# A change to a kernel

A Trainium2 kernel in raw Bass. Each change is traced through the code before it is run; then its result is given, and at the end why.

## The inputs

From the reference program:

~~~python
D_MODEL = 1024
BATCH = 1
SEQ = 2048
DEPTH = 1
DEC_BATCH = 8
DEC_SEQ = 8
PAST_LEN = 16384
PAGE_SIZE = 128
N_MIXERS = 2
SSM_WIDTH = D_MODEL // 2
SSM_GROUP = 16
SSM_GROUPS = SSM_WIDTH // SSM_GROUP
SSM_STATE = 64
SGU_WIDTH = D_MODEL
SGU_HEADS = 8
SGU_HEAD_DIM = SGU_WIDTH // SGU_HEADS
CHUNK = 128
N_EXPERT_GROUPS = 4
EXPERTS_PER_GROUP = 4
N_EXPERTS = N_EXPERT_GROUPS * EXPERTS_PER_GROUP
TOP_K = 2
D_EXPERT = D_MODEL // 4
EPS = 1e-6
kernel_name = "hybrid_s5_sgu_hmoe_step"
_drawn_inputs = setup_inputs
def setup_inputs(seed: int = 0) -> dict:
    key = jax.random.key(seed)
    ks = jax.random.split(key, 32)
    f32 = jnp.float32
    n = jnp.arange(SSM_STATE, dtype=f32)
    return {
        "x_prompt": _normal(ks[0], (BATCH, SEQ, D_MODEL), 1.0),
        "x_sample": _normal(ks[1], (DEC_BATCH, DEC_SEQ, D_MODEL), 1.0),
        "state_ssm_re": _normal(ks[2], (DEC_BATCH, SSM_GROUPS, SSM_STATE), 0.1),
        "state_ssm_im": _normal(ks[3], (DEC_BATCH, SSM_GROUPS, SSM_STATE), 0.1),
        "norm_mix": 1.0 + _normal(ks[4], (DEPTH, D_MODEL), 0.05),
        "norm_ffn": 1.0 + _normal(ks[5], (DEPTH, D_MODEL), 0.05),
        "norm_final": 1.0 + _normal(ks[6], (D_MODEL,), 0.05),
        "ssm_w_in": _normal(ks[7], (D_MODEL, SSM_WIDTH), D_MODEL ** -0.5),
        "ssm_lambda_re": -0.5 + _normal(ks[8], (SSM_GROUPS, SSM_STATE), 0.01),
        "ssm_lambda_im": math.pi * n[None, :] + _normal(ks[9], (SSM_GROUPS, SSM_STATE), 0.01),
        "ssm_log_step": jax.random.uniform(ks[10], (SSM_GROUPS,), f32, math.log(1e-3), math.log(1e-1)),
        "ssm_b_re": _normal(ks[11], (SSM_GROUPS, SSM_STATE, SSM_GROUP), (2 * SSM_GROUP) ** -0.5),
        "ssm_b_im": _normal(ks[12], (SSM_GROUPS, SSM_STATE, SSM_GROUP), (2 * SSM_GROUP) ** -0.5),
        "ssm_c_re": _normal(ks[13], (SSM_GROUPS, SSM_GROUP, SSM_STATE), (2 * SSM_STATE) ** -0.5),
        "ssm_c_im": _normal(ks[14], (SSM_GROUPS, SSM_GROUP, SSM_STATE), (2 * SSM_STATE) ** -0.5),
        "ssm_d": 1.0 + _normal(ks[15], (SSM_GROUPS, SSM_GROUP), 0.1),
        "ssm_w_out": _normal(ks[16], (SSM_WIDTH, 2 * D_MODEL), SSM_WIDTH ** -0.5),
        "sgu_w_in": _normal(ks[17], (D_MODEL, 2 * SGU_WIDTH), D_MODEL ** -0.5),
        "sgu_norm_g": 1.0 + _normal(ks[18], (SGU_WIDTH,), 0.05),
        "sgu_norm_b": _normal(ks[19], (SGU_WIDTH,), 0.02),
        "sgu_w_s": _normal(ks[20], (SGU_HEADS, CHUNK, CHUNK), CHUNK ** -0.5),
        "sgu_b_s": 1.0 + _normal(ks[21], (SGU_HEADS, CHUNK), 0.1),
        "sgu_w_out": _normal(ks[22], (SGU_WIDTH, D_MODEL), SGU_WIDTH ** -0.5),
        "moe_router_group": _normal(ks[23], (DEPTH, D_MODEL, N_EXPERT_GROUPS), D_MODEL ** -0.5),
        "moe_router_expert": _normal(ks[24], (DEPTH, D_MODEL, N_EXPERTS), D_MODEL ** -0.5),
        "moe_w_gate": _normal(ks[25], (DEPTH, N_EXPERTS, D_MODEL, D_EXPERT), D_MODEL ** -0.5),
        "moe_w_up": _normal(ks[26], (DEPTH, N_EXPERTS, D_MODEL, D_EXPERT), D_MODEL ** -0.5),
        "moe_w_down": _normal(ks[27], (DEPTH, N_EXPERTS, D_EXPERT, D_MODEL), D_EXPERT ** -0.5),
    }
def setup_inputs(seed=0):
    import zlib
    import numpy as np
    out = dict(_drawn_inputs(seed))
    spreads = {}
    factors = {}
    for name, (base, spread) in spreads.items():
        noise = np.random.default_rng([zlib.crc32(name.encode()), seed]).standard_normal(out[name].shape)
        drawn = base * np.exp(spread * noise) if base else spread * noise
        out[name] = jnp.asarray(drawn.astype(out[name].dtype))
    for name, factor in factors.items():
        out[name] = (out[name] * factor).astype(out[name].dtype)
    return out
~~~

## The kernel

This version passes the check below. Parts that the changes do not touch are left out, as marked.

~~~python
from contextlib import ExitStack
import concourse.bass as bass
from concourse import mybir
F32 = mybir.dt.float32
I32 = mybir.dt.int32
U32 = mybir.dt.uint32
F32R = mybir.dt.float32r
ALU = mybir.AluOpType
ACT = mybir.ActivationFunctionType
AX = mybir.AxisListType.X
ds = bass.ds
P = 128
D = 1024
SEQ, DECB, DECS = 2048, 8, 8
L = 8
NCH = DECB + SEQ // L
NP_CH = SEQ // L
NT = NCH * L
KD = D // P
W = 512
G, GC, ST = 32, 16, 64
PR = G // 2
CB = W // P
TT = -(-NT // P)
TF = NT // P
LAST = NT - TF * P
NG, NEG, NE = 4, 4, 16
DE = 256
SLOTS = (2 * NT + NE * (P - 1)) // P
EPS = 1e-6
INV_2PI = 0.15915494309189535
ROUND = 12582912.0
PI_HI, PI_MID, PI_LO = 6.28125, 0.0019350051879882812, 3.0199159819e-07
PI_IN = 3.1415925
RSQRT_SEED = 1597463007.0
EW = KD * 2 * DE + (DE // P) * D
CUTS, UP_CUTS = 3, 2
CW = EW // CUTS
FULL = 2 * NT // P
C_EXP, C_AT, C_NEXT, C_USED = (i * SLOTS for i in range(4))
SKIP = 1
NF = 4
def hybrid_kernel(nc, x_rows, x_cols, s0, par, b_in, c_in, d_in, gmix, gffn, gfin, w_in, w_out, w_route,
                  w_gu, w_dn, y_out, st_out):
    uD = nc.dram_tensor("u_by_step", (L, P, CB, NCH), F32, kind="Internal").ap()
    yD = nc.dram_tensor("y_by_block", (CB, P, 8, NCH), F32, kind="Internal").ap()
    x2D = nc.dram_tensor("x_sums", (NT + P, D), F32, kind="Internal").ap()
    xnD = nc.dram_tensor("x_normed", (NT, D), F32, kind="Internal").ap()
    outer = ExitStack()
    with outer:
        scope = [outer]
        def sb(name, shape, dt=F32):
            return scope[0].enter_context(nc.sbuf_tensor(name, shape, dt))
        def sem(name):
            return outer.enter_context(nc.semaphore(name))
        def cut(ap, n):
            return ap[0:n]
        pbig = outer.enter_context(nc.psum_tensor("pbig", [P, 8, 512], F32))
# ... lines 59 to 71 left out
        scope[0] = umix
        U = sb("U", [P, G, NCH])
        FO = sb("FO", [P, 2, PR, DECB + 1])
        mix = ExitStack()
        scope[0] = mix
        PAR = sb("PAR", [P, 3, PR])
        s0_sb = sb("s0_sb", [P, 2, PR, DECB])
        BC = sb("BC", [P, 4, PR, GC])
# ... lines 80 to 82 left out
        PW = sb("PW", [P, 3, L + 1, PR])
        PH = sb("PH", [P, 2, 8, PR])
        tq = sb("tq", [P, 2, PR * 4])
        BB = sb("BB", [P, 2, PR, GC])
        WT = sb("WT", [P, 2, PR, NP_CH])
        E = sb("E", [P, 2, PR, L * GC])
        CL = sb("CL", [P, 2, PR, (L + 1) * GC])
        T = sb("T", [P, G, L * GC])
        F0 = sb("F0", [P, 2, PR, DECB])
        aonly = ExitStack()
        scope[0] = aonly
# ... lines 94 to 96 left out
        AN = uT[1][:, :, :].rearrange("p b k -> p (b k)")[:, 0:5 * 9 * PR].rearrange("p (f l r) -> p f l r", f=5, l=9)
# ... lines 98 to 105 left out
        scope[0] = bonly
# ... lines 107 to 109 left out
        ES = [sb(f"ES{b}", [P, 2, P]) for b in range(2)]
        NS = [sb(f"NS{b}", [P, 2, P]) for b in range(2)]
        TS = [sb(f"TS{b}", [P, 2, P]) for b in range(2)]
        MZ = [sb(f"MZ{b}", [P, 2, 2, P]) for b in range(2)]
# ... lines 114 to 118 left out
        scope[0] = cst
# ... lines 120 to 129 left out
        xnT = sb("xnT", [P, KD, P])
        ssq = sb("ssq", [P, TT])
        nv = sb("nv", [P, 8])
        nvi = sb("nvi", [P, 2], I32)
        cst.close()
        umix.close()
        dst = ExitStack()
        scope[0] = dst
        R3 = [sb(f"R3{i}", [P, TT, 4]) for i in range(10)]
        R1 = [sb(f"R1{i}", [P, TT]) for i in range(12)]
        L4 = sb("L4", [P, TT, NG, NEG])
        E1 = sb("E1", [P, TT, NG, NEG])
        E2 = sb("E2", [P, TT, NG, NEG])
        EE = sb("EE", [P, TT, NG, NEG])
# ... lines 144 to 149 left out
        tei = sb("tei", [P, 2, NE], I32)
        desc = sb("desc", [P, 4])
        iot = sb("iot", [P, P])
        tokid = sb("tokid", [P, TT])
        si = sb("si", [P, 2, 2, TT], I32)
        sf = sb("sf", [P, 2, 2, TT])
        oh_lo = [sb(f"oh_lo{b}", [P, P]) for b in range(4)]
        oh_hi = [sb(f"oh_hi{b}", [P, 2, SLOTS]) for b in range(4)]
        cw = sb("cw", [P, 2, TT])
        slot_i = sb("slot_i", [P, 2, TT], I32)
        vals = sb("vals", [P, 2, TT, 2])
        spare = sb("spare", [P, 1])
        rowf = sb("rowf", [P, 2, SLOTS])
        cmpe = sb("cmpe", [1, SLOTS, NE])
        eof = sb("eof", [1, 6, SLOTS])
        dst.close()
        est = ExitStack()
        scope[0] = est
        xg = [sb(f"xg{b}", [P, D]) for b in range(2)]
        xgH = [sb(f"xgH{b}", [P, KD, P], F32R) for b in range(2)]
        xgL = [sb(f"xgL{b}", [P, KD, P], F32R) for b in range(2)]
        sl = sb("sl", [P, DE])
        hh = [sb(f"hh{b}", [P, DE]) for b in range(2)]
        hTH = [sb(f"hTH{b}", [P, 2, P], F32R) for b in range(2)]
        hTL = [sb(f"hTL{b}", [P, 2, P], F32R) for b in range(2)]
        yo = [sb(f"yo{b}", [P, D]) for b in range(2)]
        wst = ExitStack()
        scope[0] = wst
        WR = sb("WR", [P, 2 * EW])
        WH = sb("WH", [P, 2 * EW], F32R)
        WL = sb("WL", [P, 2 * EW], F32R)
        wst.close()
        scope[0] = est
        fx = [sb(f"fx{b}", [P, D]) for b in range(NF)]
        fo = [sb(f"fo{b}", [P, D]) for b in range(NF)]
        fss = sb("fss", [P, NF])
        fnv = sb("fnv", [P, 2, NF])
        fj = sb("fj", [P, D])
        est.close()
# ... lines 189 to 195 left out
acc_done spare_set f_in0 f_in1 f_in2 f_in3 f_sq f_out f_st0 f_st1 f_st2 f_st3 dchf f_std""".split()
        S = {n: sem(n) for n in names}
        block = outer.enter_context(nc.Block())
        def steps(eng, n, step):
            step(0, 0)
            step(1, 1)
            with eng.Fori(1, n // 2) as i:
                step(2 * i, 0)
                step(2 * i + 1, 1)
        def early(t, n=2):
            return isinstance(t, int) and t < n
        def used(eng, t):
            return eng.value_load(ctrl[0:1, ds(C_AT + t, 1)], min_val=0, max_val=EW) != SKIP
        class Chain:
            def __init__(self, eng, s):
                self.eng, self.s, self.n = eng, s, 0
            def __call__(self, ins):
                self.n += 1
                ins.then_inc(self.s, 1)
                self.eng.wait_ge(self.s, self.n)
        @block.sync
        def _(sp):
# ... lines 218 to 226 left out
            for j in range(L):
                sp.wait_ge(S["u_evac"], CB * (j + 1))
                if j + 2 < L:
                    sp.wait_ge(S["sq_done"], j + 1)
# ... lines 231 to 236 left out
                if j >= L - 4:
# ... lines 238 to 240 left out
                    for i in range(L):
                        sp.dma_start(T[i * GC:(i + 1) * GC, n * 8:(n + 1) * 8, i * GC:L * GC],
                                     Kp[n % 2][:, :, 0:(L - i) * GC]).then_inc(S["t_in"], 16)
            sp.wait_ge(S["um_done"], CB * L)
            sp.wait_ge(S["tabs_ready"], 1)
            sp.wait_ge(S["t_in"], 16 * L * 4)
            sp.dma_start(w2[:, :, :], w_out).then_inc(S["wout_in"], 16)
            for cb in range(CB):
                sp.wait_ge(S["gelu_done"], 8 * (cb + 1))
                sp.dma_start(yD[cb], U[:, cb * 8:(cb + 1) * 8, :]).then_inc(S["y_stored"], 16)
                if cb == CB - 1:
                    sp.wait_ge(S["fo_done"], 2 * PR)
                    sp.wait_ge(S["y_done"], G)
                sp.wait_ge(S["y_stored"], 16 * (cb + 1))
                for g in range(8):
                    sp.dma_start(U[g * GC:(g + 1) * GC, cb * 8:(cb + 1) * 8, :],
                                 yD[cb].rearrange("(i c) g k -> g c i k", c=GC)[g]).then_inc(S["y_in"], 16)
            sp.dma_start(st_out, FO[:, :, :, :]).then_inc(S["st_stored"], 16)
            def c_load(t, b, rows=P):
                if not early(t):
                    sp.wait_ge(S["x2_done"], t - 1)
                sp.dma_start(cut(xr[b], rows)[:, :], x_rows[ds(t * P, rows), :]).then_inc(S[f"xr_in{b}"], 16)
            def c_store(t, b, rows=P):
                sp.wait_ge(S["x2_done"], t + 1)
                sp.dma_start(x2D[ds(t * P, rows), :], cut(x2[b], rows)[:, :]).then_inc(S[f"x2_st{b}"], 16)
                sp.wait_ge(S["xn_done"], t + 1)
                sp.dma_start(xnD[ds(t * P, rows), :], cut(xn[b], rows)[:, :]).then_inc(S[f"xn_st{b}"], 16)
# ... lines 268 to 277 left out
                c_store(2 * i + 1, 1)
                c_load(2 * i + 3, 1)
            c_store(TF - 2, 0)
            c_load(TF, 0, LAST)
            c_store(TF - 1, 1)
            c_store(TF, 0, LAST)
            sp.wait_ge(S["ctl_done"], 1)
            for e in range(NE):
                if e >= 1:
                    sp.wait_ge(S["wts"], 32 * e)
                if e >= 2:
                    sp.wait_ge(S["lo_split"], CUTS * (e - 1))
                at = e % 2 * EW
                sp.dma_start(WR[:, at:at + KD * 2 * DE], w_gu[e]).then_inc(S["wts"], 16)
                sp.dma_start(WR[:, at + KD * 2 * DE:at + EW], w_dn[e]).then_inc(S["wts"], 16)
            def f_load(t, b, rows=P):
                sp.dma_start(cut(fx[b], rows)[:, :], x2D[ds(t * P, rows), :]).then_inc(S[f"f_in{b}"], 16)
            def f_store(t, b, rows=P):
                sp.wait_ge(S["f_out"], t + 1)
                sp.dma_start(y_out[ds(t * P, rows), :], cut(fo[b], rows)[:, :]).then_inc(S[f"f_st{b}"], 16)
# ... lines 298 to 313 left out
        def _(pool):
# ... lines 315 to 325 left out
            def cmul(ore, oim, are, aim, bre, bim, ta, tb):
                ch(pool.tensor_tensor(ta, are, bre, ALU.mult))
                ch(pool.tensor_tensor(ore, aim, bim, ALU.mult))
                ch(pool.tensor_tensor(ore, ta, ore, ALU.subtract))
                ch(pool.tensor_tensor(ta, are, bim, ALU.mult))
                ch(pool.tensor_tensor(oim, aim, bre, ALU.mult))
                ch(pool.tensor_tensor(oim, ta, oim, ALU.add))
            m, hp = L + 1, PR // 2
            def v4(ap):
                return ap.rearrange("p r (d c) -> p r d c", c=GC)
            def over_c(ap, h):
                return ap[:, :, h].rearrange("p d r -> p r d").unsqueeze(3).to_broadcast([P, hp, m, GC])
            def over_d(ap, h):
                return ap[:, h, :].unsqueeze(2).to_broadcast([P, hp, m, GC])
            for h in (slice(0, hp), slice(hp, PR)):
# ... lines 341 to 372 left out
            pool.memset(p1[:, 0:1], 0.0).then_inc(S["tabs_ready"], 1)
            pool.wait_ge(S["um_done"], CB * L)
            pool.wait_ge(S["u_evac"], CB * L)
            pool.wait_ge(S["u_stored"], 16 * L)
            pool.wait_ge(S["t_in"], 16 * L * 4)
# ... lines 378 to 380 left out
            def b_copy_e(r, b):
                if not early(r):
                    pool.wait_ge(S["tr_done"], r - 1)
                pool.tensor_copy(ES[b][:, :, :], E[:, :, ds(r, 1), :].rearrange("p a o k -> p a (o k)")).then_inc(S["es_done"], 1)
            def b_copy(r, b):
                if not early(r):
                    pool.wait_ge(S["y_done"], 2 * r - 2)
                pool.tensor_copy(NS[b][:, :, :], CL[:, :, ds(r, 1), GC:(L + 1) * GC].rearrange("p a o k -> p a (o k)")).then_inc(S["cp_done"], 1)
                pool.tensor_copy(TS[b][:, :, :], T[:, ds(2 * r, 2), :]).then_inc(S["cp_done"], 1)
                pool.tensor_copy(Sp[b][:, :, 0:DECB], s0_sb[:, :, ds(r, 1), :].rearrange("p a o k -> p a (o k)")).then_inc(S["cp_done"], 1)
# ... lines 391 to 399 left out
            for b in range(2):
                b_copy(PR - 2 + b, b)
            pool.wait_ge(S["y_in"], 16 * CB * 8)
            yflat = U[:, :, :].rearrange("p (b i) k -> p b (i k)", b=CB)
            def c_copy(t, b, rows=P):
                if not early(t):
                    pool.wait_ge(S["ys_lo"], t - 1)
                pool.tensor_copy(ys[b][:, :, 0:rows], yflat[:, :, ds(t * P, rows)]).then_inc(S["ys_done"], 1)
# ... lines 408 to 412 left out
            for b in range(2):
                pool.wait_ge(S[f"xn_st{b}"], 16 * (TF // 2 + 1 - b))
                pool.wait_ge(S[f"x2_st{b}"], 16 * (TF // 2 + 1 - b))
            pool.iota(iot[:, :], [[1, P]], base=0, channel_multiplier=0, allow_small_or_imprecise_dtypes=True).then_inc(S["d_iota"], 1)
            pool.iota(tokid[:, :], [[P, TT]], base=1, channel_multiplier=1, allow_small_or_imprecise_dtypes=True).then_inc(S["d_iota"], 1)
            pool.iota(spare[:, :], [[0, 1]], base=NT + 1, channel_multiplier=1, allow_small_or_imprecise_dtypes=True).then_inc(S["d_iota"], 1)
            pool.iota(desc[:, :], [[-1, 4]], base=4, channel_multiplier=0, allow_small_or_imprecise_dtypes=True).then_inc(S["d_iota"], 1)
            pool.wait_ge(S["ctl_done"], 1)
            def gather(t):
                if t >= 2:
                    pool.wait_ge(S["xgt_done"], 2 * t - 2)
                pool.indirect_dma_start(xg[t % 2][:, :], None, xnD,
                                        bass.IndirectOffsetOnAxis(ap=token_of[:, t:t + 1], axis=0)).then_inc(S[f"gat{t % 2}"], 16)
            def scatter(t):
                pool.wait_ge(S["dn_evac"], t + 1)
                if t >= 1:
                    pool.wait_ge(S["acc_done"], 16 * t)
                pool.indirect_dma_start(x2D, bass.IndirectOffsetOnAxis(ap=sum_of[:, t:t + 1], axis=0), yo[t % 2][:, :], None,
                                        compute_op=ALU.add).then_inc(S["acc_done"], 16)
            def if_used(transfer, t):
                if t < FULL:
                    transfer(t)
                else:
                    with pool.If(used(pool, t)):
                        transfer(t)
# ... lines 438 to 444 left out
        def _(act):
# ... lines 446 to 453 left out
            def a_step(j, b):
                i = j // 2 if isinstance(j, int) else None
                act.wait_ge(S[f"x_in{b}"], 8 * (j - b) + 16)
                if not (isinstance(j, int) and j == 0):
                    act.wait_ge(S["red_done"], j)
                act.activation(sq[:, :, :], xT[b][:, :, :], ACT.Square).then_inc(S["sq_done"], 1)
                act.wait_ge(S["var_done"], j + 1)
                act.activation(rst[b][:, :], rst[b][:, :], ACT.Sqrt).then_inc(S["std_done"], 1)
            def k_out(n):
                act.wait_ge(S["k_done"], n + 1)
                if n >= 2:
                    act.wait_ge(S["t_in"], 16 * L * (n - 1))
                for h in range(2):
                    act.activation(Kp[n % 2][:, :, :].rearrange("c (r h) k -> c r h k", h=2)[:, :, h, :],
                                   pbig[0:GC, 6 + h, :].rearrange("p (g k) -> p g k", g=4), ACT.Copy).then_inc(S["k_evac"], 1)
            for j in range(L):
                a_step(j, j % 2)
# ... lines 471 to 473 left out
            def b_mz(r, b):
                act.wait_ge(S["tr_done"], r + 1)
                if not early(r):
                    act.wait_ge(S["v_done"], r - 1)
                tr = pbig[:, 4, 0:2 * P].rearrange("p (a m) -> p a m", a=2)
                act.activation(MZ[b][:, 0, :, 0:ST], tr[:, :, 0:ST], ACT.Copy).then_inc(S["mz_done"], 1)
                act.activation(MZ[b][:, 1, :, ST:P], tr[:, :, ST:P], ACT.Copy).then_inc(S["mz_done"], 1)
            def b_gelu(r):
                for g in range(2):
                    act.wait_ge(S["y_done"], 2 * r + g + 1)
                    act.activation(U[:, ds(2 * r + g, 1), :].rearrange("p o k -> p (o k)"), pbig[:, 5 + g, 0:NCH],
                                   ACT.Gelu_apprx_tanh).then_inc(S["gelu_done"], 1)
# ... lines 486 to 494 left out
                for b in range(2):
                    b_gelu(2 * i + b)
            b_gelu(PR - 2)
            b_gelu(PR - 1)
            act.wait_ge(S["wout_in"], 16)
            act.wait_ge(S["gelu_done"], G)
            act.wait_ge(S["y_stored"], 16 * CB)
            for n in (2, 3, 0, 1):
                c = slice(n * 512, (n + 1) * 512)
                act.activation(w2H[:, :, c], w2[:, :, c], ACT.Copy).then_inc(S["w2_hi"], 1)
            def c_y_hi(t, b, rows=P):
                act.wait_ge(S["ys_done"], t + 1)
                if not early(t):
                    act.wait_ge(S["a_done"], 4 * t - 4)
                act.activation(ysH[b][:, :, 0:rows], ys[b][:, :, 0:rows], ACT.Copy).then_inc(S["ys_hi"], 1)
            def c_gate(t, b, rows=P):
                if not early(t, 1):
                    act.wait_ge(S["x2_done"], t)
                for n in range(2):
                    act.wait_ge(S["a_done"], 4 * t + 3 + n)
                    act.activation(sg[0:rows, n * 512:(n + 1) * 512], pbig[0:rows, 2 + n, :], ACT.Sigmoid).then_inc(S["sig_done"], 1)
                act.wait_ge(S["x2_done"], t + 1)
                act.activation(junk[0:rows, :], x2[b][0:rows, :], ACT.Square, accum_out=ssq[0:rows, ds(t, 1)]).then_inc(S["ssq_done"], 1)
            def c_turned(t, rows=P):
                for n in range(2):
                    act.wait_ge(S["xt_done"], 2 * t + n + 1)
                    if n == 0 and not early(t, 1):
                        act.wait_ge(S["rl_done"], t)
                    act.activation(xnT[:, 4 * n:4 * n + 4, 0:rows],
                                   pbig[:, 4 + n, :].rearrange("p (a m) -> p a m", a=4)[:, :, 0:rows], ACT.Copy).then_inc(S["xt_evac"], 1)
            def c_routed(t, rows=P):
                act.wait_ge(S["rl_done"], t + 1)
                act.activation(logit[0:rows, ds(t, 1), :].rearrange("p o k -> p (o k)"), pbig[0:rows, 6, 0:20], ACT.Copy).then_inc(S["rl_evac"], 1)
            c_y_hi(0, 0)
            c_y_hi(1, 1)
# ... lines 530 to 554 left out
            c_turned(TF, LAST)
            c_routed(TF, LAST)
            act.wait_ge(S["exp_in"], 1)
            act.activation(R3[1][:, :, :], R3[0][:, :, :], ACT.Exp).then_inc(S["exp_d"], 1)
            act.wait_ge(S["exp_in"], 2)
            act.activation(R1[5][:, :], R1[4][:, :], ACT.Exp).then_inc(S["exp_d"], 1)
            act.wait_ge(S["ctl_done"], 1)
            def e_x(s, b):
                if not early(s):
                    act.wait_ge(S["gu_done"], s - 1)
                for n in range(2):
                    act.wait_ge(S["xgt_done"], 2 * s + n + 1)
                    act.activation(xgH[b][:, 4 * n:4 * n + 4, :], pbig[:, 4 + n, :].rearrange("p (a m) -> p a m", a=4), ACT.Copy).then_inc(S["xgt_evac"], 1)
            def e_silu(s, b):
                act.wait_ge(S["gu_done"], s + 1)
                if not early(s, 1):
                    act.wait_ge(S["h_done"], s)
                act.activation(sl[:, :], pbig[:, 6, 0:DE], ACT.Silu).then_inc(S["sl_done"], 1)
            def e_y(s, b, maybe=False):
                if maybe:
                    with act.If(used(act, s)):
                        e_y_out(s, b)
                    with act.Else():
                        act.wait_ge(S["dn_done"], s + 2)
                        act.wait_ge(S["dn_evac"], s)
                        act.nop().then_inc(S["dn_evac"], 1)
                else:
                    e_y_out(s, b)
            def e_y_out(s, b):
                act.wait_ge(S["dn_done"], s + 2)
                if not early(s):
                    act.wait_ge(S["acc_done"], 16 * s - 16)
                act.wait_ge(S["ctl_done"], 1)
                act.activation(yo[b][:, :].rearrange("p (a m) -> p a m", a=2), pbig[:, 0:2, :], ACT.Copy,
                               scale=cw_of[:, ds(s, 1)]).then_inc(S["dn_evac"], 1)
            def e_word(s):
                return act.value_load(ctrl[0:1, ds(C_NEXT + s, 1)], min_val=0, max_val=EW)
            def e_split(s, to, part):
                with act.If(to != SKIP):
                    if part == 0:
                        e = act.value_load(ctrl[0:1, ds(C_EXP + s, 1)], min_val=0, max_val=NE - 1)
                        act.wait_ge(S["wts"], e * 32 + 64)
                    if not early(s, 1):
                        act.wait_ge(S["dn_done"] if part else S["gu_done"], s + part)
                    act.wait_ge(S["ctl_done"], 1)
                    for c in (range(UP_CUTS), range(UP_CUTS, CUTS))[part]:
                        act.activation(WH[:, ds(to + c * CW, CW)], WR[:, ds(to + c * CW, CW)], ACT.Copy).then_inc(S["hi_split"], 1)
            act.wait_ge(S["wts"], 32)
            for c in range(CUTS):
                act.activation(WH[:, c * CW:(c + 1) * CW], WR[:, c * CW:(c + 1) * CW], ACT.Copy).then_inc(S["hi_split"], 1)
            def e_act(s, b, to, ahead=True, last=False, maybe=False):
                then = None
                if not last:
                    e_split(s, to, 0)
                e_silu(s, b)
                if not last:
                    e_x(s + 1, 1 - b)
                    if ahead:
                        then = e_word(s + 1)
                if not early(s, 1):
                    e_y(s - 1, 1 - b, maybe)
                if not last:
                    e_split(s, to, 1)
                return then
# ... lines 619 to 621 left out
            def four(i, maybe):
                to = e_word(4 * i + 2)
                for n in range(2, 6):
                    to = e_act(4 * i + n, n % 2, to, ahead=n < 5, maybe=maybe)
# ... lines 626 to 634 left out
            def f_norm(t, b, rows=P):
                act.wait_ge(S[f"f_in{b}"], 16 * (t // NF) + 16 if isinstance(t, int) else 4 * (t - b) + 16)
                act.activation(fj[0:rows, :], fx[b][0:rows, :], ACT.Square, accum_out=fss[0:rows, b:b + 1]).then_inc(S["f_sq"], 1)
                act.wait_ge(S["f_sq"], t + 1)
                if not early(t, NF):
                    act.wait_ge(S["f_out"], t - NF + 1)
                act.activation(fnv[0:rows, 0, b:b + 1], fss[0:rows, b:b + 1], ACT.Sqrt, scale=1.0 / D,
                               bias=epsc[0:rows, 0:1]).then_inc(S["f_std"], 1)
# ... lines 643 to 649 left out
        def _(pe):
            def k_groups(n):
                pe.wait_ge(S["cl_ready"], 1)
                if n >= 1:
                    pe.wait_ge(S["k_evac"], 2 * n)
                for h in range(2):
                    for q in range(4):
                        r = 4 * n + q
                        for a in range(2):
                            mm = pe.matmul(pbig[0:GC, 6 + h, q * P:(q + 1) * P], BB[h * ST:(h + 1) * ST, a, r, :],
                                           CL[h * ST:(h + 1) * ST, a, r, 0:L * GC], start=(a == 0), stop=(a == 1))
                mm.then_inc(S["k_done"], 1)
            pe.wait_ge(S["w_scaled"], KD)
            pe.wait_ge(S["c_pool"], 1)
# ... lines 664 to 696 left out
            def b_out(r, b):
                pe.wait_ge(S["cp_done"], 3 * r + 3)
                pe.wait_ge(S["sp_done"], 2 * r + 2)
                for g in range(2):
                    if not early(r, 1):
                        pe.wait_ge(S["gelu_done"], 2 * r - 1 + g)
                    h = g * ST
                    out = pbig[:, 5 + g, 0:NCH]
                    pe.matmul(out, TS[b][:, g, :], U[:, ds(2 * r + g, 1), :].rearrange("p o k -> p (o k)"), start=True, stop=False)
                    pe.matmul(out, NS[b][h:h + ST, 0, :], Sp[b][h:h + ST, 0, 0:NCH], start=False, stop=False)
                    pe.matmul(out, NS[b][h:h + ST, 1, :], Sp[b][h:h + ST, 1, 0:NCH], start=False, stop=True).then_inc(S["y_done"], 1)
# ... lines 708 to 720 left out
            def c_proj(t, b, ns, rows=P):
                if 2 in ns:
                    pe.wait_ge(S["ys_lo"], t + 1)
                for n in ns:
# ... lines 725 to 728 left out
                    for k in range(CB):
# ... lines 730 to 732 left out
                        mm = pe.matmul(pbig[0:rows, n, :], ysL[b][:, k, 0:rows], w2H[:, k, c], start=False, stop=(k == CB - 1))
                    mm.then_inc(S["a_done"], 1)
            def c_turn(t, b, rows=P):
                pe.wait_ge(S["xn_done"], t + 1)
                for n in range(2):
                    if not early(t, 1):
                        pe.wait_ge(S["xt_evac"], 2 * t - 1 + n)
                    for k in range(4):
                        mm = pe.transpose(pbig[:, 4 + n, k * P:k * P + rows], xn[b][0:rows, (4 * n + k) * P:(4 * n + k + 1) * P],
                                          ident[0:rows, 0:rows])
                    mm.then_inc(S["xt_done"], 1)
            def c_logit(t, rows=P):
                pe.wait_ge(S["xt_evac"], 2 * t + 2)
                if not early(t, 1):
                    pe.wait_ge(S["rl_evac"], t)
                for k in range(KD):
                    mm = pe.matmul(pbig[0:rows, 6, 0:20], xnT[:, k, 0:rows], wr_sb[:, k, :], start=(k == 0), stop=(k == KD - 1))
                mm.then_inc(S["rl_done"], 1)
            def c_step(t, b, rows=P, prev=2):
                c_proj(t, b, (2, 3), rows)
                if prev > 1:
                    c_logit(t - 2)
                c_proj(t, b, (0, 1), rows)
                if prev > 0:
                    c_turn(t - 1, 1 - b)
# ... lines 758 to 763 left out
            c_logit(TF - 1)
            c_turn(TF, 0, LAST)
            c_logit(TF, LAST)
            pe.wait_ge(S["d_ready"], 1)
            pe.matmul(pbig[:, 0, 0:TT * NE], upper[:, :], EE[:, :, :, :].rearrange("p t g e -> p (t g e)"), start=True, stop=True)
            pe.matmul(pbig[:, 1, 0:TT * NE], ones[:, :], EE[:, :, :, :].rearrange("p t g e -> p (t g e)"), start=True, stop=True).then_inc(S["cnt_done"], 1)
            for n in range(2 * TT):
                pe.wait_ge(S["one_hot_done"], n + 1)
                mm = pe.matmul(pbig[:, 2, 0:2 * SLOTS], oh_lo[n % 4][:, :], oh_hi[n % 4][:, :, :].rearrange("p a s -> p (a s)"), start=(n == 0), stop=(n == 2 * TT - 1))
                mm.then_inc(S["tbl_done"], 1)
            pe.wait_ge(S["ctl_done"], 1)
            pe.nop().then_inc(S["dn_done"], 1)
            def e_turn(s, b, at=None):
                if at is None:
                    e_turn_rows(s, b)
                else:
                    with pe.If(at != SKIP):
                        e_turn_rows(s, b)
                    with pe.Else():
                        pe.wait_ge(S["xgt_lo"], 2 * s)
                        pe.nop().then_inc(S["xgt_done"], 2)
            def e_turn_rows(s, b):
                pe.wait_ge(S[f"gat{b}"], 8 * (s - b) + 16)
                for n in range(2):
                    if not early(s, 1):
                        pe.wait_ge(S["xgt_evac"], 2 * s - 1 + n)
                        pe.wait_ge(S["xgt_lo"], 2 * s - 1 + n)
                    for k in range(4):
                        mm = pe.transpose(pbig[:, 4 + n, k * P:(k + 1) * P], xg[b][:, (4 * n + k) * P:(4 * n + k + 1) * P], ident[:, :])
                    mm.then_inc(S["xgt_done"], 1)
            def e_up(s, b, off, e, maybe):
                pe.wait_ge(S["xgt_evac"], 2 * s + 2)
                if not early(s, 1):
                    pe.wait_ge(S["h_done"], s)
                pe.wait_ge(S["lo_split"], e * CUTS + UP_CUTS)
                pe.wait_ge(S["ctl_done"], 1)
                if maybe:
                    with pe.If(off != SKIP):
# ... lines 802 to 806 left out
            def e_up_products(s, b, off):
                for k in range(KD):
                    w = ds(off + k * 2 * DE, 2 * DE)
                    pe.matmul(pbig[:, 6, :], xgH[b][:, k, :], WH[:, w], start=(k == 0), stop=False)
                    pe.matmul(pbig[:, 6, :], xgH[b][:, k, :], WL[:, w], start=False, stop=False)
                pe.wait_ge(S["xgt_lo"], 2 * s + 2)
                for k in range(KD):
                    mm = pe.matmul(pbig[:, 6, :], xgL[b][:, k, :], WH[:, ds(off + k * 2 * DE, 2 * DE)], start=False, stop=(k == KD - 1))
                mm.then_inc(S["gu_done"], 1)
            def e_hturn(s, b):
                pe.wait_ge(S["h_done"], s + 1)
                if not early(s, 1):
                    pe.wait_ge(S["ht_evac"], s)
                for k in range(2):
                    mm = pe.transpose(pbig[:, 7, k * P:(k + 1) * P], hh[b][:, k * P:(k + 1) * P], ident[:, :])
                mm.then_inc(S["ht_done"], 1)
            def e_down(s, b, off, e, maybe):
                pe.wait_ge(S["ht_evac"], s + 1)
                if not early(s, 1):
                    pe.wait_ge(S["dn_evac"], s)
                pe.wait_ge(S["lo_split"], e * CUTS + CUTS)
                pe.wait_ge(S["ctl_done"], 1)
                if maybe:
                    with pe.If(off != SKIP):
# ... lines 831 to 835 left out
            def e_down_products(s, b, off):
                for n in range(2):
                    for k in range(2):
                        w = ds(off + (KD * 2 * DE + k * D + n * 512), 512)
                        pe.matmul(pbig[:, n, :], hTH[b][:, k, :], WH[:, w], start=(k == 0), stop=False)
                        pe.matmul(pbig[:, n, :], hTH[b][:, k, :], WL[:, w], start=False, stop=False)
                        mm = pe.matmul(pbig[:, n, :], hTL[b][:, k, :], WH[:, w], start=False, stop=(k == 1))
                mm.then_inc(S["dn_done"], 1)
            def words(s):
                return (pe.value_load(ctrl[0:1, ds(C_AT + s, 1)], min_val=0, max_val=EW),
                        pe.value_load(ctrl[0:1, ds(C_EXP + s, 1)], min_val=0, max_val=NE - 1))
            def e_step(s, b, before, last=False, maybe=False, turned=False):
                now = words(s)
                if before and not turned:
                    e_hturn(s - 1, 1 - b)
                e_up(s, b, *now, maybe)
                if not last:
                    e_turn(s + 1, 1 - b, words(s + 1)[0] if maybe else None)
                if before:
                    e_down(s - 1, 1 - b, *before, maybe)
                return now
# ... lines 857 to 859 left out
            def four(i, maybe):
                now = words(4 * i + 1)
                for n in range(2, 6):
                    now = e_step(4 * i + n, n % 2, now, maybe=maybe, turned=maybe and n == 2)
# ... lines 864 to 876 left out
        def _(dve):
# ... lines 878 to 906 left out
            def cmul(ore, oim, are, aim, bre, bim, ta, tb):
                ch(tt(ta, are, bre, ALU.mult))
                ch(tt(tb, aim, bim, ALU.mult))
                ch(tt(ore, ta, tb, ALU.subtract))
                ch(tt(ta, are, bim, ALU.mult))
                ch(tt(tb, aim, bre, ALU.mult))
                ch(tt(oim, ta, tb, ALU.add))
# ... lines 914 to 919 left out
                def bc(a):
                    return PW[:, a, lo:lo + 1, :].to_broadcast([P, lo, PR])
# ... lines 922 to 1000 left out
                    dve.tensor_copy(FO[:, :, ds(r, 1), DECB:DECB + 1].rearrange("p a o k -> p a (o k)"), Sp[b][:, :, NCH:NCH + 1]).then_inc(S["fo_done"], 2)
# ... lines 1002 to 1010 left out
            def c_y_lo(t, b, rows=P):
                dve.wait_ge(S["ys_hi"], t + 1)
                tt(ysL[b][:, :, 0:rows], ys[b][:, :, 0:rows], ysH[b][:, :, 0:rows].bitcast(F32), ALU.subtract).then_inc(S["ys_lo"], 1)
            NC = 12
            def c_mix(t, b, rows=P):
                at = [0]
                def lk(ins):
                    at[0] += 1
                    ins.then_inc(S["dchc"], 1)
                    dve.wait_ge(S["dchc"], NC * t + at[0])
# ... lines 1021 to 1056 left out
            def b4(ap):
                return ap.unsqueeze(2).to_broadcast(n3)
            def first_max(oh, src, mx, ta):
                dch(dve.tensor_reduce(mx, src, AX, ALU.max))
                dch(tt(ta, src, b4(mx), ALU.is_equal))
                dch(tt(ta, ta, desc[:, :].unsqueeze(1).to_broadcast(n3), ALU.mult))
                dch(dve.tensor_reduce(R1[11][:, :], ta, AX, ALU.max))
                dch(tt(oh, ta, b4(R1[11][:, :]), ALU.is_equal))
# ... lines 1065 to 1112 left out
            for c, EX in enumerate((E1, E2)):
                ef = EX[:, :, :, :].rearrange("p t g e -> p t (g e)")
                dch(tt(ef, ef, spos[:, :, :], ALU.mult))
                dch(dve.tensor_reduce(R1[8 + c][:, :], ef, AX, ALU.add))
                dch(ts(slot_i[:, c, :], R1[8 + c][:, :], -1.0, None, ALU.add))
                dch(ts(si[:, c, 0, :], slot_i[:, c, :], 7, None, ALU.arith_shift_right))
                dch(ts(si[:, c, 1, :], slot_i[:, c, :], P - 1, None, ALU.bitwise_and))
                dch(dve.tensor_copy(vals[:, c, :, 0], tokid[:, :]))
                dch(dve.tensor_copy(vals[:, c, :, 1], cw[:, c, :]))
            dch(dve.tensor_copy(sf[:, :, :, :], si[:, :, :, :]))
            for n in range(2 * TT):
                c, t = n % 2, n // 2
                if n >= 4:
                    dve.wait_ge(S["tbl_done"], n - 3)
                dch(ts(oh_lo[n % 4][:, :], iot[:, :], sf[:, c, 1, t:t + 1], None, ALU.is_equal))
                stt(oh_hi[n % 4][:, :, :], iot[:, 0:SLOTS].unsqueeze(1).to_broadcast([P, 2, SLOTS]), sf[:, c, 0, t:t + 1],
                    vals[:, c, t, :].unsqueeze(2).to_broadcast([P, 2, SLOTS]), ALU.is_equal, ALU.mult).then_inc(S["one_hot_done"], 1)
            dch(tt(cmpe[:, :, :], cum[0:1, :].unsqueeze(1).to_broadcast([1, SLOTS, NE]), iot[0:1, 0:SLOTS].unsqueeze(2).to_broadcast([1, SLOTS, NE]), ALU.is_le))
            e_ = eof[:, 0, :]
            dch(dve.tensor_reduce(e_, cmpe[:, :, :], AX, ALU.add))
            dch(ts(e_, e_, float(NE - 1), None, ALU.min))
            def word(c):
                return ctrl[:, c:c + SLOTS]
# ... lines 1136 to 1140 left out
            dch(ts(n_, word(C_AT), -float(EW), float(EW - SKIP), ALU.mult, ALU.add))
            dch(tt(n_, n_, f_, ALU.mult))
            dch(ts(word(C_NEXT), n_, float(SKIP), None, ALU.add))
            dch(ts(n_, iot[0:1, 0:SLOTS], cum[0:1, NE - 1:NE], float(SKIP - EW), ALU.is_ge, ALU.mult))
            dch(stt(word(C_AT), word(C_AT), float(EW), n_, ALU.mult, ALU.add))
            dch(dve.tensor_copy(ctrl[:, C_USED:C_USED + 1], cum[0:1, NE - 1:NE]))
            dve.wait_ge(S["tbl_done"], 2 * TT)
            held = pbig[:, 2, 0:SLOTS]
            dch(ts(token_of[:, :], held, 1.0, -1.0, ALU.max, ALU.add))
            dch(ts(rowf[:, 0, :], held, 0.0, spare[:, 0:1], ALU.is_equal, ALU.mult))
            dch(stt(rowf[:, 1, :], held, -1.0, rowf[:, 0, :], ALU.add, ALU.add))
            dch(dve.tensor_copy(sum_of[:, :], rowf[:, 1, :]))
            dch(dve.tensor_copy(cw_of[:, :], pbig[:, 2, SLOTS:2 * SLOTS]))
            dve.nop().then_inc(S["ctl_done"], 1)
            def e_x_lo(s, b):
                for n in range(2):
                    dve.wait_ge(S["xgt_evac"], 2 * s + n + 1)
                    if n == 0 and not early(s):
                        dve.wait_ge(S["gu_done"], s - 1)
                    tt(xgL[b][:, 4 * n:4 * n + 4, :], pbig[:, 4 + n, :].rearrange("p (a m) -> p a m", a=4),
                       xgH[b][:, 4 * n:4 * n + 4, :].bitcast(F32), ALU.subtract).then_inc(S["xgt_lo"], 1)
            def e_h(s, b):
                dve.wait_ge(S["sl_done"], s + 1)
                if not early(s):
                    dve.wait_ge(S["ht_done"], s - 1)
                tt(hh[b][:, :], sl[:, :], pbig[:, 6, DE:2 * DE], ALU.mult).then_inc(S["h_done"], 1)
            def e_ht(s, b):
                dve.wait_ge(S["ht_done"], s + 1)
                if not early(s):
                    dve.wait_ge(S["dn_done"], s)
                ht = pbig[:, 7, 0:2 * P].rearrange("p (a m) -> p a m", a=2)
                dve.tensor_copy(hTH[b][:, :, :], ht).then_inc(S["dche"], 1)
                dve.wait_ge(S["dche"], s + 1)
                tt(hTL[b][:, :, :], ht, hTH[b][:, :, :].bitcast(F32), ALU.subtract).then_inc(S["ht_evac"], 1)
            def e_word(s):
                return dve.value_load(ctrl[0:1, ds(C_NEXT + s, 1)], min_val=0, max_val=EW)
            def e_split(s, to, part):
                with dve.If(to != SKIP):
                    e = dve.value_load(ctrl[0:1, ds(C_EXP + s, 1)], min_val=0, max_val=NE - 1)
                    for c in (range(UP_CUTS), range(UP_CUTS, CUTS))[part]:
                        dve.wait_ge(S["hi_split"], e * CUTS + (CUTS + c + 1))
                        dve.wait_ge(S["ctl_done"], 1)
                        w = ds(to + c * CW, CW)
                        tt(WL[:, w], WR[:, w], WH[:, w].bitcast(F32), ALU.subtract).then_inc(S["lo_split"], 1)
            for c in range(CUTS):
                dve.wait_ge(S["hi_split"], c + 1)
                w = ds(c * CW, CW)
                tt(WL[:, w], WR[:, w], WH[:, w].bitcast(F32), ALU.subtract).then_inc(S["lo_split"], 1)
            e_x_lo(0, 0)
            def e_step(s, b, to, ahead=True, last=False):
                then = None
                if not last:
                    e_split(s, to, 0)
                e_h(s, b)
                if not last:
                    e_x_lo(s + 1, 1 - b)
                    if ahead:
                        then = e_word(s + 1)
                e_ht(s, b)
                if not last:
                    e_split(s, to, 1)
                return then
            to = e_step(0, 0, e_word(0))
            e_step(1, 1, to, ahead=False)
            def four(i):
                to = e_word(4 * i + 2)
                for n in range(2, 6):
                    to = e_step(4 * i + n, n % 2, to, ahead=n < 5)
# ... lines 1209 to 1216 left out
            def f_scale(t, b, rows=P):
                dve.wait_ge(S["f_std"], t + 1)
                dve.reciprocal(fnv[0:rows, 1, b:b + 1], fnv[0:rows, 0, b:b + 1]).then_inc(S["dchf"], 1)
                dve.wait_ge(S["dchf"], t + 1)
                if not early(t, NF):
                    dve.wait_ge(S[f"f_st{b}"], 16 * (t // NF) if isinstance(t, int) else 4 * (t - b))
                stt(fo[b][0:rows, :], fx[b][0:rows, :], fnv[0:rows, 1, b:b + 1], gl_b[0:rows, :], ALU.mult, ALU.mult).then_inc(S["f_out"], 1)
            for b in range(NF):
                f_scale(b, b)
# ... lines 1226 to 1229 left out
def kernel(**inputs):
# ... lines 1231 to 1234 left out
    def order(p, s):
        rows = np.concatenate([s.reshape(NCH - NP_CH, L, -1), p.reshape(NP_CH, L, -1)], 0)
        return np.ascontiguousarray(rows.transpose(1, 0, 2))
    def states(x):
        x = x.reshape(x.shape[:-2] + (PR, 2, ST))
        x = np.moveaxis(x, (-2, -1, -3), (0, 1, 2))
        x = x.reshape((P, PR) + x.shape[3:])
        return x
# ... lines 1243 to 1248 left out
    def chans(v):
        return v.reshape(PR, 2, ST, GC).transpose(1, 2, 0, 3).reshape(P, PR, GC)
# ... lines 1251 to 1266 left out
    ins = {k: nc.dram_tensor(f"in_{k}", v.shape, mybir.dt.from_np(v.dtype), kind="ExternalInput").ap()
           for k, v in arrays.items()}
    y_out = nc.dram_tensor("out_y", (NT, D), F32, kind="ExternalOutput").ap()
    st_out = nc.dram_tensor("out_st", (P, 2, PR, DECB + 1), F32, kind="ExternalOutput").ap()
# ... lines 1271 to 1280 left out
~~~

## The check

Each version is built for the chip and then run in the instruction-level simulator with its race detector on. The run must end, and the outputs must be finite and agree with the reference within bounds. A version can fail by a data race, a semaphore race, a deadlock, NaN or inf, wrong values, a read of memory that it has not written, or a refusal by the build. The simulator fills memory that was never written with NaN and refuses most reads of bytes that still belong to an earlier tile. The race detector takes semaphore waits and drains, with what follows from them, as order. Queue order serves between TensorE's matmuls and transposes, except in the row-tile case below; on another engine it does not order a compute instruction's write after an earlier compute instruction's read, whatever the distance. It also counts as data races, when nothing orders them, two engines on one PSUM bank and 32-partition quadrant, reads included; two matmuls from different row tiles of one tiling mode into one bank and quadrant; and two Pool instructions in which different Q7 cores both read or both write the same 16 partitions, the cores being counted from each operand's start partition. A wait on an engine's compute instruction covers its earlier compute instructions. Most reads of SBUF or PSUM bytes last written under another tensor's name are refused, padding included.

## Change 1, to the kernel above

~~~diff
--- before.py
+++ after.py
@@ -133,6 +133,11 @@
         nvi = sb("nvi", [P, 2], I32)
         cst.close()
         umix.close()
+        wst = ExitStack()
+        scope[0] = wst
+        WR = sb("WR", [P, 2 * EW])
+        WH = sb("WH", [P, 2 * EW], F32R)
+        WL = sb("WL", [P, 2 * EW], F32R)
         dst = ExitStack()
         scope[0] = dst
         R3 = [sb(f"R3{i}", [P, TT, 4]) for i in range(10)]
@@ -153,14 +158,13 @@
         tokid = sb("tokid", [P, TT])
         si = sb("si", [P, 2, 2, TT], I32)
         sf = sb("sf", [P, 2, 2, TT])
-        oh_lo = [sb(f"oh_lo{b}", [P, P]) for b in range(4)]
-        oh_hi = [sb(f"oh_hi{b}", [P, 2, SLOTS]) for b in range(4)]
+        oh_lo = sb("oh_lo", [P, 2, TT, P])
+        oh_hi = sb("oh_hi", [P, 2, TT, 2, SLOTS])
         cw = sb("cw", [P, 2, TT])
         slot_i = sb("slot_i", [P, 2, TT], I32)
-        vals = sb("vals", [P, 2, TT, 2])
         spare = sb("spare", [P, 1])
         rowf = sb("rowf", [P, 2, SLOTS])
-        cmpe = sb("cmpe", [1, SLOTS, NE])
+        cmpe = oh_hi[0:1, 0, 0:SLOTS * NE // (2 * SLOTS), :, :].rearrange("p t a s -> p (t a s)").rearrange("p (s e) -> p s e", e=NE)
         eof = sb("eof", [1, 6, SLOTS])
         dst.close()
         est = ExitStack()
@@ -173,12 +177,9 @@
         hTH = [sb(f"hTH{b}", [P, 2, P], F32R) for b in range(2)]
         hTL = [sb(f"hTL{b}", [P, 2, P], F32R) for b in range(2)]
         yo = [sb(f"yo{b}", [P, D]) for b in range(2)]
-        wst = ExitStack()
-        scope[0] = wst
-        WR = sb("WR", [P, 2 * EW])
-        WH = sb("WH", [P, 2 * EW], F32R)
-        WL = sb("WL", [P, 2 * EW], F32R)
+        est.close()
         wst.close()
+        est = ExitStack()
         scope[0] = est
         fx = [sb(f"fx{b}", [P, D]) for b in range(NF)]
         fo = [sb(f"fo{b}", [P, D]) for b in range(NF)]
@@ -281,7 +282,7 @@
             c_load(TF, 0, LAST)
             c_store(TF - 1, 1)
             c_store(TF, 0, LAST)
-            sp.wait_ge(S["ctl_done"], 1)
+            sp.wait_ge(S["d_iota"], 4)
             for e in range(NE):
                 if e >= 1:
                     sp.wait_ge(S["wts"], 32 * e)
@@ -417,6 +418,10 @@
             pool.iota(tokid[:, :], [[P, TT]], base=1, channel_multiplier=1, allow_small_or_imprecise_dtypes=True).then_inc(S["d_iota"], 1)
             pool.iota(spare[:, :], [[0, 1]], base=NT + 1, channel_multiplier=1, allow_small_or_imprecise_dtypes=True).then_inc(S["d_iota"], 1)
             pool.iota(desc[:, :], [[-1, 4]], base=4, channel_multiplier=0, allow_small_or_imprecise_dtypes=True).then_inc(S["d_iota"], 1)
+            for c in range(CUTS):
+                pool.wait_ge(S["hi_split"], c + 1)
+                w = slice(c * CW, (c + 1) * CW)
+                pool.tensor_tensor(WL[:, w], WR[:, w], WH[:, w].bitcast(F32), ALU.subtract).then_inc(S["lo_split"], 1)
             pool.wait_ge(S["ctl_done"], 1)
             def gather(t):
                 if t >= 2:
@@ -498,7 +503,7 @@
             b_gelu(PR - 1)
             act.wait_ge(S["wout_in"], 16)
             act.wait_ge(S["gelu_done"], G)
-            act.wait_ge(S["y_stored"], 16 * CB)
+            act.wait_ge(S["fo_done"], 2 * PR)
             for n in (2, 3, 0, 1):
                 c = slice(n * 512, (n + 1) * 512)
                 act.activation(w2H[:, :, c], w2[:, :, c], ACT.Copy).then_inc(S["w2_hi"], 1)
@@ -558,6 +563,9 @@
             act.activation(R3[1][:, :, :], R3[0][:, :, :], ACT.Exp).then_inc(S["exp_d"], 1)
             act.wait_ge(S["exp_in"], 2)
             act.activation(R1[5][:, :], R1[4][:, :], ACT.Exp).then_inc(S["exp_d"], 1)
+            act.wait_ge(S["wts"], 32)
+            for c in range(CUTS):
+                act.activation(WH[:, c * CW:(c + 1) * CW], WR[:, c * CW:(c + 1) * CW], ACT.Copy).then_inc(S["hi_split"], 1)
             act.wait_ge(S["ctl_done"], 1)
             def e_x(s, b):
                 if not early(s):
@@ -599,9 +607,6 @@
                     act.wait_ge(S["ctl_done"], 1)
                     for c in (range(UP_CUTS), range(UP_CUTS, CUTS))[part]:
                         act.activation(WH[:, ds(to + c * CW, CW)], WR[:, ds(to + c * CW, CW)], ACT.Copy).then_inc(S["hi_split"], 1)
-            act.wait_ge(S["wts"], 32)
-            for c in range(CUTS):
-                act.activation(WH[:, c * CW:(c + 1) * CW], WR[:, c * CW:(c + 1) * CW], ACT.Copy).then_inc(S["hi_split"], 1)
             def e_act(s, b, to, ahead=True, last=False, maybe=False):
                 then = None
                 if not last:
@@ -767,9 +772,11 @@
             pe.wait_ge(S["d_ready"], 1)
             pe.matmul(pbig[:, 0, 0:TT * NE], upper[:, :], EE[:, :, :, :].rearrange("p t g e -> p (t g e)"), start=True, stop=True)
             pe.matmul(pbig[:, 1, 0:TT * NE], ones[:, :], EE[:, :, :, :].rearrange("p t g e -> p (t g e)"), start=True, stop=True).then_inc(S["cnt_done"], 1)
-            for n in range(2 * TT):
-                pe.wait_ge(S["one_hot_done"], n + 1)
-                mm = pe.matmul(pbig[:, 2, 0:2 * SLOTS], oh_lo[n % 4][:, :], oh_hi[n % 4][:, :, :].rearrange("p a s -> p (a s)"), start=(n == 0), stop=(n == 2 * TT - 1))
+            for c in range(2):
+                pe.wait_ge(S["one_hot_done"], c + 1)
+                for t in range(TT):
+                    mm = pe.matmul(pbig[:, 2, 0:2 * SLOTS], oh_lo[:, c, t, :], oh_hi[:, c, t, :, :].rearrange("p a s -> p (a s)"),
+                                   start=(c == 0 and t == 0), stop=(c == 1 and t == TT - 1))
                 mm.then_inc(S["tbl_done"], 1)
             pe.wait_ge(S["ctl_done"], 1)
             pe.nop().then_inc(S["dn_done"], 1)
@@ -1117,16 +1124,18 @@
                 dch(ts(slot_i[:, c, :], R1[8 + c][:, :], -1.0, None, ALU.add))
                 dch(ts(si[:, c, 0, :], slot_i[:, c, :], 7, None, ALU.arith_shift_right))
                 dch(ts(si[:, c, 1, :], slot_i[:, c, :], P - 1, None, ALU.bitwise_and))
-                dch(dve.tensor_copy(vals[:, c, :, 0], tokid[:, :]))
-                dch(dve.tensor_copy(vals[:, c, :, 1], cw[:, c, :]))
             dch(dve.tensor_copy(sf[:, :, :, :], si[:, :, :, :]))
-            for n in range(2 * TT):
-                c, t = n % 2, n // 2
-                if n >= 4:
-                    dve.wait_ge(S["tbl_done"], n - 3)
-                dch(ts(oh_lo[n % 4][:, :], iot[:, :], sf[:, c, 1, t:t + 1], None, ALU.is_equal))
-                stt(oh_hi[n % 4][:, :, :], iot[:, 0:SLOTS].unsqueeze(1).to_broadcast([P, 2, SLOTS]), sf[:, c, 0, t:t + 1],
-                    vals[:, c, t, :].unsqueeze(2).to_broadcast([P, 2, SLOTS]), ALU.is_equal, ALU.mult).then_inc(S["one_hot_done"], 1)
+            for c in range(2):
+                def over(ap, n):
+                    return ap.unsqueeze(2).to_broadcast([P, TT, n])
+                tiles, places = (iot[:, 0:n].unsqueeze(1).to_broadcast([P, TT, n]) for n in (SLOTS, P))
+                tok, wgt = oh_hi[:, c, :, 0, :], oh_hi[:, c, :, 1, :]
+                dch(tt(wgt, tiles, over(sf[:, c, 0, :], SLOTS), ALU.is_equal))
+                dch(tt(tok, wgt, over(tokid[:, :], SLOTS), ALU.mult))
+                dch(tt(wgt, wgt, over(cw[:, c, :], SLOTS), ALU.mult))
+                tt(oh_lo[:, c, :, :], places, over(sf[:, c, 1, :], P), ALU.is_equal).then_inc(S["one_hot_done"], 1)
+            dve.wait_ge(S["one_hot_done"], 2)
+            dve.wait_ge(S["tbl_done"], 1)
             dch(tt(cmpe[:, :, :], cum[0:1, :].unsqueeze(1).to_broadcast([1, SLOTS, NE]), iot[0:1, 0:SLOTS].unsqueeze(2).to_broadcast([1, SLOTS, NE]), ALU.is_le))
             e_ = eof[:, 0, :]
             dch(dve.tensor_reduce(e_, cmpe[:, :, :], AX, ALU.add))
@@ -1144,7 +1153,7 @@
             dch(ts(n_, iot[0:1, 0:SLOTS], cum[0:1, NE - 1:NE], float(SKIP - EW), ALU.is_ge, ALU.mult))
             dch(stt(word(C_AT), word(C_AT), float(EW), n_, ALU.mult, ALU.add))
             dch(dve.tensor_copy(ctrl[:, C_USED:C_USED + 1], cum[0:1, NE - 1:NE]))
-            dve.wait_ge(S["tbl_done"], 2 * TT)
+            dve.wait_ge(S["tbl_done"], 2)
             held = pbig[:, 2, 0:SLOTS]
             dch(ts(token_of[:, :], held, 1.0, -1.0, ALU.max, ALU.add))
             dch(ts(rowf[:, 0, :], held, 0.0, spare[:, 0:1], ALU.is_equal, ALU.mult))
@@ -1182,10 +1191,7 @@
                         dve.wait_ge(S["ctl_done"], 1)
                         w = ds(to + c * CW, CW)
                         tt(WL[:, w], WR[:, w], WH[:, w].bitcast(F32), ALU.subtract).then_inc(S["lo_split"], 1)
-            for c in range(CUTS):
-                dve.wait_ge(S["hi_split"], c + 1)
-                w = ds(c * CW, CW)
-                tt(WL[:, w], WR[:, w], WH[:, w].bitcast(F32), ALU.subtract).then_inc(S["lo_split"], 1)
+            dve.wait_ge(S["lo_split"], CUTS)
             e_x_lo(0, 0)
             def e_step(s, b, to, ahead=True, last=False):
                 then = None
~~~

### Trace

1. Hunks, in order.
 - Allocation: `WR`, `WH`, `WL` move to the base left by `umix.close()`, below `dst`.
 - `oh_lo` becomes [P,2,TT,P] and `oh_hi` [P,2,TT,2,SLOTS]. `vals` goes, and `cmpe` becomes a view of `oh_hi`.
 - `est` and `wst` close, and a new `est` holds `fx`, `fo`, `fj`.
 - SP: the weight loads wait on `d_iota` 4 instead of `ctl_done`.
 - Pool: three `WL` subtractions are added, increasing `lo_split`.
 - ACT: `y_stored` 16*CB becomes `fo_done` 2*PR before `w2H`, and the first `WH` split moves ahead of `ctl_done`.
 - PE: two rounds of TT matmuls into bank 2, with `one_hot_done` and `tbl_done` now counting to 2.
 - DVE: one-hots are built in bulk, a `tbl_done` 1 wait precedes `cmpe`, the last table wait is 2, and the first split becomes a wait on `lo_split` CUTS.

2. Constants. NCH = 264, NT = 2112, TT = 17, TF = 16, LAST = 64. SLOTS = (4224 + 2032) // 128 = 48. EW = 6144, CW = 2048, FULL = 33.

3. Space. `WR`, `WH`, `WL` take 49152 bytes each per partition, 147456 together. The printed part of `dst` is `R3` 2720, `R1` 816, `L4`..`EE` 4352, `tei` 128, `desc` 16, `iot` 512, `tokid` 68, `si` and `sf` 544, `oh_lo` 17408, `oh_hi` 13056, `cw` and `slot_i` 272, `spare` 4, `rowf` 384, `eof` 1152: 41432. The sum is 188888 plus lines 144 to 149 and the outer tensors. The old expert phase took 147456 + 39936 (`xg` to `yo`) = 187392 plus the outer tensors. The new sum is about 1.5 KiB plus six left-out lines above that. The Trainium skill's SBUF page gives about 208 KiB usable. The total cannot be formed, but nothing printed brings it near.

4. View for `cmpe`. 48*16 // 96 = 8, so it is `oh_hi[0:1, 0, 0:8, :, :]`: 8*2*48 = 768 contiguous elements, split as 48 by 16. The shape matches its use, and it starts at partition 0 like its inputs. Do PE reads of those bytes end before the write? They belong to c = 0. PE increments `tbl_done` after t = 16 of c = 0, and DVE has `dve.wait_ge(S["tbl_done"], 1)`. The c = 1 matmuls read a different half. Closed by that wait.

5. One-hot values. For c = 0: `wgt` = (iot == sf hi), shape [128,17,48]; `tok` = wgt*tokid; then `wgt` *= cw. Each is under `dch`, so each finishes before the next. Using `wgt` before its overwrite is right, since `tok` is taken first. `oh_lo` compares 128 places with sf lo and increments `one_hot_done`. The old code computed the same products from `vals`. The `c` in `over(sf[:, c, 0, :])` is evaluated at call time. Every operand has at most three dims. Both inputs start at partition 0, so no quadrant hazard arises on VectorE.

6. PE table. c = 0 waits `one_hot_done` 1 and runs t = 0..16 with start only at t = 0; c = 1 waits 2 and stops at t = 16. This is one group over 96 columns of bank 2, with `start` once. The earlier matmuls use banks 0 and 1. A place receives one nonzero term, so the changed order leaves the sum alone. DVE's final wait of 2 matches the two increments, and `held` is read after it.

7. Deadlock? Pool iotas give `d_iota` 4; SP loads expert 0; ACT, after its second exp, waits `wts` 32, copies and raises `hi_split` to 3; Pool subtracts and raises `lo_split` to 3; DVE, having posted `ctl_done`, waits `lo_split` 3. Pool then waits `ctl_done`, which needs `tbl_done` 2 from PE and no Pool work after the iotas. There is no cycle. SP at e = 2 waits `lo_split` 3, which is met.

8. Semaphore order. `lo_split` now has two writers. Pool makes 1..3, and DVE's own increments follow `dve.wait_ge(S["lo_split"], CUTS)`, so they cannot meet PE's wait of 2 or 3 for e = 0 early. `wts` 32 needs both e = 0 transfers, because SP itself waits 32 before issuing e = 1. Exact.

9. The Pool instruction. `pool.tensor_tensor(WL, WR, WH.bitcast(F32), subtract)` has all operands in SBUF, so the ban on PSUM from GpSimd is not touched. Operands begin at partition 0, so each Q7 core keeps its own 16. `WR` is seen through `hi_split`, whose ACT copies come after `wts` 32. The output dtype F32R is the one DVE used; the Trainium skill does not say Pool may not write it. Slices 0..2047, 2048..4095 and 4096..6143 are disjoint.

10. Weight writes over old tensors. `U` fills bytes 0..33791 of this base and `FO` 33792..34943. Expert 0 of `WR` lands in 0..24575, and expert 1 in 24576..49151. Is `U` free? The Pool `c_copy` reads precede Pool's iotas, and `xn_st` at the last count means the last tile went through. `FO` is read by the `st_out` DMA; its `st_stored` wait is not printed. In the old layout `yo0` sat at 31744..35839, also over `FO`. Where that order comes from lies in left-out lines, and whether it precedes `d_iota` is not shown.

11. Other early writes are `WH` 49152..73727 and `WL` 98304..122879. The second halves come after `ctl_done`. If `w2`, `w2H`, `w2L` (32768 each) come first in `cst`, they span 34944..133247 and contain these. The last readers of `w2H` and `w2L` are the c_proj matmuls of tile 16, which precede its x2, its xn and the `xn_st` wait on Pool. The order of lines 120 to 129 is left out.

12. `dst` now begins at 147456, over the tail of `cst`. Pool's `iot`, `desc` and `tokid` follow the wait on both stores. Could they meet `xn` or `xnT`, which PE reads in `c_turn(TF, 0, LAST)` and `c_logit(TF, LAST)`? Pool has no printed wait on those. The iotas fall around 155 to 162 KB, and `spare` near 187 KB or above; `xnT` is near the end of `cst`. Positions depend on left-out lines, so no overlap can be named. DVE's first `dst` writes presumably follow waits in lines 1021 to 1056, also left out.

13. The `y_stored` wait removed from ACT. It covered the DMA reads of `U`; ACT writes only `w2H` next, and SP itself waits `y_stored` before refilling `U`. Its other order (t_in, um_done) comes through `wout_in`, issued after those waits. `fo_done` reaches 32, as SP's wait shows. Nothing printed is lost.

14. Tail. `fx` began where `WR` began (39936) and does so again (0), so `fx`, `fo`, `fj` meet the same weight bytes as before. `xg` to `yo` still lie over bytes of `dst`. Gathers wait `ctl_done`, and that nop follows DVE's chained waits and `tbl_done` 2; ACT and PE also wait `ctl_done`.

15. Weighing. Logic, counts and values close on printed lines. The riskiest new accesses are the weight loads over `U` and `FO`, and the iotas; for most of these the Pool waits on `xn_st` and `x2_st` before `d_iota` close them. The remaining doubt is a data race with PE's last reads of `xn` or `xnT`, or with `st_out`, which only left-out placement could decide. The forecast is a pass, with a race as the main alternative.

Verdict before the run: it passes the check (chance of passing: 64 in 100).

### Result

The version passed the check.

## Why change 1 passed

A near version failed with a semaphore race:

~~~text
SemaphoreRace: DVE (I-8016) increments semaphore 189:lo_split from 3 to 4 and is not ordered after SP (I-310)'s wait for it >= 3, which can be met by Pool (I-903) (incremented it to 1), Pool (I-905) (incremented it to 2), Pool (I-907) (incremented it to 3) and also by Pool (I-903) (incremented it to 1), Pool (I-905) (incremented it to 2) and this update: on hardware the wait may pass after either.
~~~

From that version to this one:

~~~diff
--- before.py
+++ after.py
@@ -1192,4 +1192,5 @@
                         w = ds(to + c * CW, CW)
                         tt(WL[:, w], WR[:, w], WH[:, w].bitcast(F32), ALU.subtract).then_inc(S["lo_split"], 1)
+            dve.wait_ge(S["lo_split"], CUTS)
             e_x_lo(0, 0)
             def e_step(s, b, to, ahead=True, last=False):
~~~

The delicate place is `lo_split`, which now has two writers. Pool's three subtractions take it to 1, 2 and 3. DVE's `e_split` then raises it for later experts. SP, at e = 2, waits `lo_split` >= CUTS * (2 - 1) = 3 before it loads new weights over expert 0's half of `WR`.

The near version lacks `dve.wait_ge(S["lo_split"], CUTS)`. There DVE's first `e_split` waits only on `hi_split` (ACT) and `ctl_done`, neither of which depends on Pool's subtractions. The `e_x_lo(0, 0)` before it does wait, through ACT and PE, on Pool's gather, but Pool issues that gather without waiting for its subtractions. The message reports the result: SP's wait can be met by Pool's three increments, or by Pool's first two and DVE's. SP could then overwrite `WR` while Pool's third subtraction still reads it (not run on a chip).

With the wait, DVE adds only after all three Pool increments, so its update cannot be one of the three that meet SP's wait.

The rule, that an increment which a wait did not count, but which could stand in for one that it counted, must be ordered after the wait or after the increments that it counted, fits the message. Before change 1, DVE made every `lo_split` increment itself, in one order. The table count is safe too: `dve.wait_ge(S["tbl_done"], 1)` stands before `cmpe` overwrites part of `oh_hi`'s c = 0 half.

The trace in hindsight. Step 8 decided it: it names two writers of `lo_split` and closes them with `dve.wait_ge(S["lo_split"], CUTS)`. It argues for PE's wait and not for SP's wait of 3, which the near version's message names; step 7 only notes that SP's wait is met. The byte sums in step 3 (41432, 188888, 187392) and the counts in steps 2 and 4 recompute. Steps 3, 10, 11 and 12 rested on left-out lines, and the `cst` order in step 11 is a guess. The pass settles, for the simulator, the doubts over space, `st_out`, and PE's last reads of `xn` and `xnT`; which lines order these is not printed.

To carry over. When part of a counted semaphore's increments moves to another engine, check every waiter on that semaphore, DMA issuers included, and look for a wait that holds the second writer back until the first writer's share is complete or until that waiter's wait has passed.
